# A change to a kernel

A Trainium2 kernel in Tile for eight cores. Each change is traced through the code before it is run; then its result is given, and at the end why.

## The inputs

From the reference program:

~~~python
D_MODEL = 4096
BATCH = 1
SEQ = 256
DEPTH = 1
D_MIX = D_MODEL
D_POOL = D_MIX // 4
D_ATTN = D_MIX // 2
D_SSM = D_MIX - D_POOL - D_ATTN
POOL_WINDOWS = (2, 4, 8, 16)
N_POOL_GROUPS = len(POOL_WINDOWS)
POOL_GROUP = D_POOL // N_POOL_GROUPS
HEAD_DIM = 128
N_HEADS = D_ATTN // HEAD_DIM
Q_BLOCK = 128
SSM_GROUP = 16
N_SSM_GROUPS = D_SSM // SSM_GROUP
SSM_STATE = 64
D_IN = 2 * D_POOL + 4 * D_ATTN + 2 * D_SSM
EPS = 1e-6
kernel_name = "hybrid_pool_stickbreak_s5_parallel"
_SPLIT_SIZES = (D_POOL, D_POOL, D_ATTN, D_ATTN, D_ATTN, D_ATTN, D_SSM, D_SSM)
_SPLIT_OFFSETS = tuple(int(v) for v in np.cumsum(_SPLIT_SIZES)[:-1])
_drawn_inputs = setup_float32
def setup_float32(seed: int = 0) -> dict:
    key = jax.random.key(0)
    ks = jax.random.split(key, 20)
    f32 = jnp.float32
    nrm = lambda k, shape, s: jax.random.normal(k, shape, f32) * s
    n_idx = jnp.arange(SSM_STATE, dtype=f32)
    return {
        "x": jax.random.normal(ks[0], (BATCH, SEQ, D_MODEL), f32),
        "ln_g": 1.0 + nrm(ks[1], (DEPTH, D_MODEL), 0.02),
        "w_in": nrm(ks[2], (DEPTH, D_MODEL, D_IN), D_MODEL ** -0.5),
        "w_pool": nrm(ks[3], (DEPTH, N_POOL_GROUPS, POOL_GROUP, POOL_GROUP), POOL_GROUP ** -0.5),
        "pool_scale": 1.0 + nrm(ks[4], (DEPTH, D_POOL), 0.1),
        "lam_re": -0.5 + nrm(ks[5], (DEPTH, N_SSM_GROUPS, SSM_STATE), 0.01),
        "lam_im": math.pi * n_idx + nrm(ks[6], (DEPTH, N_SSM_GROUPS, SSM_STATE), 0.01),
        "log_dt": jax.random.uniform(ks[7], (DEPTH, N_SSM_GROUPS), f32,
                                     math.log(1e-3), math.log(1e-1)),
        "b_re": nrm(ks[8], (DEPTH, N_SSM_GROUPS, SSM_STATE, SSM_GROUP), (2 * SSM_GROUP) ** -0.5),
        "b_im": nrm(ks[9], (DEPTH, N_SSM_GROUPS, SSM_STATE, SSM_GROUP), (2 * SSM_GROUP) ** -0.5),
        "c_re": nrm(ks[10], (DEPTH, N_SSM_GROUPS, SSM_GROUP, SSM_STATE), (2 * SSM_STATE) ** -0.5),
        "c_im": nrm(ks[11], (DEPTH, N_SSM_GROUPS, SSM_GROUP, SSM_STATE), (2 * SSM_STATE) ** -0.5),
        "d_skip": nrm(ks[12], (DEPTH, D_SSM), 1.0),
        "w_glu": nrm(ks[13], (DEPTH, D_SSM, 2 * D_SSM), D_SSM ** -0.5),
        "b_glu": nrm(ks[14], (DEPTH, 2 * D_SSM), 0.01),
        "branch_g": 1.0 + nrm(ks[15], (DEPTH, D_MIX), 0.02),
        "w_out": nrm(ks[16], (DEPTH, D_MIX, D_MODEL), (2 * DEPTH * D_MIX) ** -0.5),
        "final_g": 1.0 + nrm(ks[17], (D_MODEL,), 0.02),
    }
def setup_float32(seed=0):
    import zlib
    import numpy as np
    out = dict(_drawn_inputs(seed))
    spreads = {}
    factors = {'ln_g': 4.689,
     'pool_scale': 2.977,
     'lam_re': 64.0,
     'lam_im': 41.112,
     'log_dt': 41.944,
     'b_re': 57.328,
     'b_im': 57.784,
     'c_re': 58.176,
     'c_im': 58.624,
     'b_glu': 29.004,
     'branch_g': 20.529,
     'final_g': 8.168}
    for name, (base, spread) in spreads.items():
        noise = np.random.default_rng([zlib.crc32(name.encode()), seed]).standard_normal(out[name].shape)
        drawn = base * np.exp(spread * noise) if base else spread * noise
        out[name] = __import__('jax').numpy.asarray(drawn.astype(out[name].dtype))
    for name, factor in factors.items():
        out[name] = (out[name] * factor).astype(out[name].dtype)
    return out
def setup_inputs():
    return {k: jnp.asarray(v).astype(jnp.bfloat16) for k, v in setup_float32(0).items()}
~~~

## The kernel

This version passes the check below. Parts that the changes do not touch are left out, as marked.

~~~python
import numpy as np
import ml_dtypes
from contextlib import ExitStack
from concourse import bass, mybir, replica_groups
from concourse.libnrt import PhysicalAddress, get_dma_mask_from_physical
N_CORES = 8
EPS = 1e-6
ACT = mybir.ActivationFunctionType
ALU = mybir.AluOpType
AX = mybir.AxisListType
BF = mybir.dt.bfloat16
F32 = mybir.dt.float32
EN = mybir.EngineType
SHARD = ("core_a", "core_b", "hbm")
PAIRED = ("core_b", "hbm", "core_a")
def blk(c):
    return 2 * (c % 4) + c // 4
def input_shard_spec():
    return {
        "w_out": (None, None, SHARD),
        "pool_scale": (None, PAIRED),
        "d_skip": (None, PAIRED),
# ... lines 23 to 32 left out
def _consts():
    i = np.arange(128)
    parity = np.stack([((i // 16) % 2 == 0), ((i // 16) % 2 == 1)], axis=1).astype(np.float32)
    band = np.zeros((4, 256, 256), np.float32)
    for g, w in enumerate((2, 4, 8, 16)):
        for l in range(256):
            lo = max(0, l - w + 1)
            band[g, lo : l + 1, l] = 1.0 / min(l + 1, w)
            band[g, l, l] -= 1.0
    return parity.astype(ml_dtypes.bfloat16), band.astype(ml_dtypes.bfloat16)
class Peers:
    def __init__(self, arm):
        self.arm = arm
        self.rank = arm.logical % N_CORES
        self.base = arm.logical - self.rank
    def phys(self, rank):
        return replica_groups.logical_to_physical_core_id(self.base + rank, self.arm.node_id_4)
    def send(self, cc, rank, out, in_, sem):
        dst = self.phys(rank)
        pa = PhysicalAddress.from_phys(dst, node_id=self.arm.node_id_4)
        cc.remote_dma(out, in_, remote_sem=sem, pid=pa.pnc, routing_id=pa.rid,
                      dma_engine_mask=get_dma_mask_from_physical(self.arm.pa.phys, dst))
    def inc(self, src, dst):
        return bin(get_dma_mask_from_physical(self.phys(src), self.phys(dst))).count("1")
def kernel(tc, ins, outs):
    nc = tc.nc
    V, S, G, T, SP = nc.vector, nc.scalar, nc.gpsimd, nc.tensor, nc.sync
# ... lines 60 to 62 left out
    groups = [list(range(N_CORES))]
    x = ins["x"]
    w_in = ins["w_in"]
    with ExitStack() as es:
        pool = es.enter_context(tc.sbuf_pool(name="sb", bufs=1))
        psA = es.enter_context(tc.psum_pool(name="psA", bufs=3))
        psT = es.enter_context(tc.psum_pool(name="psT", bufs=2))
        psM = es.enter_context(tc.psum_pool(name="psM", bufs=3))
        es.enter_context(tc.manual_schedule(engines={EN.PE, EN.DVE, EN.Activation, EN.Pool}))
        def sb(shape, dt, name):
            return pool.tile(shape, dt, name=name, tag=name)
        def acc(name):
            return psA.tile([128, 512], F32, name=name, tag="acc")
        def misc(name):
            return psM.tile([128, 512], F32, name=name, tag="misc")
        def tps(name):
            return psT.tile([128, 1024], BF, name=name, tag="tp")
        def tpf(name):
            return psT.tile([128, 512], F32, name=name, tag="tp")
        m1 = sb([128, 256], BF, "m1")
        xsl = sb([128, 2, 2, 128], BF, "xsl")
        xsw = sb([128, 2, 2, 128], BF, "xsw")
        pl = sb([128, 256], BF, "pl")
        psw = sb([128, 2, 256], BF, "psw")
        r1 = sb([128, 8, 256], BF, "r1")
        m2 = sb([128, 256 + 6], F32, "m2")
        r2 = sb([128, 8, 256 + 6], F32, "r2")
        m2b = m2[:, 0:256].bitcast(BF)
        r2b = r2[:].bitcast(BF)
        m3 = [sb([128, 256], BF, f"m3{h}") for h in range(2)]
        gsl = sb([128, 2, 256], BF, "gsl")
        gsw = sb([128, 2, 256], BF, "gsw")
        m4 = [sb([128, 258], F32, f"m4{t}") for t in range(2)]
        xn = pool.tile([128, 2, 4096], BF, name="xn", tag="xn")
        xv = x[0].rearrange("(t p) d -> p t d", p=128)
        def load_x(j):
            SP.dma_start(out=xn[:, :, j * 512:(j + 1) * 512], in_=xv[:, :, j * 512:(j + 1) * 512])
        load_x(0)
        apid = S.partition_id()
        lrows = sb([32, 128], BF, "lrows")
        SP.dma_start(out=lrows[:], in_=ins["ln_g"][0].rearrange("(r c) -> r c", c=128))
        pid = SP.partition_id()
        pblk = (pid % 4) * 2 + pid // 4
        identt = sb([128, 128], BF, "identt")
        ident = identt[:]
        G.memset(ident, 0.0)
        G.affine_select(out=ident, in_=ident, pattern=[[-1, 128]], compare_op=ALU.not_equal, fill=1.0, base=0, channel_multiplier=1)
        rows = sb([10, 128], BF, "rows")
        G.dma_start(out=rows[0:4, :], in_=ins["lam_re"][0].rearrange("(j q) p -> j (q p)", q=2))
        G.dma_start(out=rows[4:8, :], in_=ins["lam_im"][0].rearrange("(j q) p -> j (q p)", q=2))
        ldt = sb([4, 2], BF, "ldt")
        G.dma_start(out=ldt[:], in_=ins["log_dt"][0].rearrange("(j q) -> j q", q=2))
        G.dma_start(out=rows[8:9, :], in_=ins["pool_scale"][:, :])
        G.dma_start(out=rows[9:10, :], in_=ins["d_skip"][:, :])
        tim = sb([128, 256], F32, "tim")
        G.iota(tim[:], [[1, 256]], base=0, channel_multiplier=0, allow_small_or_imprecise_dtypes=True)
# ... lines 119 to 125 left out
        G.dma_start(out=parity[:], in_=const_d[:, :])
# ... lines 127 to 131 left out
        eye32 = sb([128, 128], F32, "eye32")
        G.tensor_copy(eye32[:], ident)
        def triangle(out, inside, fill, above):
            G.memset(out, inside)
            sign = 1 if above else -1
            G.affine_select(out=out, in_=out, pattern=[[sign, 128]], compare_op=ALU.is_gt if above else ALU.is_ge,
                            fill=fill, base=0, channel_multiplier=-sign)
# ... lines 139 to 147 left out
        ang = pool.tile([128, 4, 256], F32, name="ang", tag="ang")[:]
        kk = pool.tile([128, 4, 256], F32, name="kk", tag="kk")[:]
        paced = []
        def pace(inst, depth):
            if len(paced) >= depth:
                tc.add_manual_dep(inst.ins, paced[-depth].ins.name,
                                  mybir.DependencyInfo(mybir.DependencyClass.Sync, mybir.DependencyReason.DATA),
                                  reason="short DMA queues beside the exchanges")
            paced.append(inst)
        wt = {}
        wqk = pool.tile([128, 2, 32, 256], BF, name="wqk", tag="wqk")
        def load_w(name, first, width, chunk):
            t = wqk[:, "qk".index(name)] if name in ("q", "k") else (
                pool.tile([128, 32, 256], BF, name="w_" + name, tag="w256", bufs=2))
            wt[name] = t
            def one(c, eng=SP, first=first):
                return eng.dma_start(
                    out=t[:, c * chunk:(c + 1) * chunk, :],
                    in_=w_in[0, c * chunk * 128:(c + 1) * chunk * 128, bass.ds(first, width)]
                    .rearrange("(t p) n -> p t n", p=128),
                )
            return one
        def load_all(name, first, width, ch, depth):
            ld = load_w(name, first, width, ch)
            for j in range(32 // ch):
                pace(ld(j), depth)
# ... lines 174 to 180 left out
        for j in range(8):
            pace(lq(j), 4)
            pace(lk(j), 4)
            if j == 3:
                band = sb([128, 2, 256], BF, "band")
                SP.dma_start(out=band[:], in_=band_d[bass.ds(pid % 4, 1), :, :].rearrange("o (t p) l -> p (o t) l", p=128))
                rowsL = sb([6, 128], BF, "rowsL")
                SP.dma_start(out=rowsL[0:1, :], in_=ins["branch_g"][:, bass.ds(pblk * 128, 128)])
                SP.dma_start(out=rowsL[1:2, :], in_=ins["branch_g"][:, bass.ds(pblk * 128 + 3072, 128)])
                SP.dma_start(out=rowsL[2:4, :], in_=ins["branch_g"][0, bass.ds(pid * 256 + 1024, 256)].rearrange("(r c) -> r c", c=128))
                SP.dma_start(out=rowsL[4:5, :], in_=ins["b_glu"][:, bass.ds(pblk * 128, 128)])
                SP.dma_start(out=rowsL[5:6, :], in_=ins["b_glu"][:, bass.ds(pblk * 128 + 1024, 128)])
        load_all("v", pid * 256 + 6144, 256, 4, 4)
        load_all("g", (pid // 4) * (11264 - 1024) + (pid % 4) * 256 + 1024, 256, 4, 6)
        wpool = sb([128, 2, 128], BF, "wpool")
        SP.dma_start(out=wpool[:], in_=ins["w_pool"][0, 0].rearrange("(t p) d -> p t d", p=128))
        wglu = sb([128, 8, 2, 128], BF, "wglu")
        for i in range(2):
            pace(SP.dma_start(out=wglu[:, :, i, :], in_=ins["w_glu"][0, :, bass.ds(pblk * 128 + 1024 * i, 128)].rearrange("(t p) n -> p t n", p=128)), 4)
        load_all("ag", pid * 256 + 8192, 256, 4, 4)
        fg = sb([128, 512], BF, "fg")
        SP.dma_start(out=fg[:], in_=ins["final_g"][:].partition_broadcast(128))
        wo = pool.tile([128, 32, 512], BF, name="wo", tag="wqk")
        wov = ins["w_out"][0].rearrange("(t p) n -> p t n", p=128)
        for first, step in ((0, 1), (4, 1), (24, 1), (28, 1), (8, 2), (16, 2), (9, 2), (17, 2)):
            for a in (first, first + 2 * step):
                kts = slice(a, a + step + 1, step)
                pace(SP.dma_start(out=wo[:, kts, :], in_=wov[:, kts, :]), 4)
        junkA = sb([128, 512], BF, "junkA")
        junkV = sb([128, 512], BF, "junkV")
        warmt = sb([128, 256], BF, "warmt")
        warm = warmt[:]
        V.memset(warm, 0.0)
        epsh = sb([128, 8], F32, "epsh")
        V.memset(epsh[:], -0.5)
        epsn = sb([128, 16], F32, "epsn")
        V.memset(epsn[:], EPS / 16)
        onesf = sb([128, 128], F32, "onesf")
        V.memset(onesf[:], 1.0)
        halfpi = sb([128, 1], F32, "halfpi")
        V.memset(halfpi[:], float(np.float32(np.pi / 2)))
        tload = sb([128, 1], F32, "tload")
        S.activation(tload[:], halfpi[:], ACT.Exp)
        ones1 = sb([128, 1], BF, "ones1")
        V.memset(ones1[:], 1.0)
        dpid = V.partition_id()
        wps = misc("warm")
        def warmup(n):
            for _ in range(n):
                T.matmul(wps[:, 0:256], warm[:, 0:128], warm, start=True, stop=True, skip_group_check=True)
        warmup(12)
        xT = sb([128, 32, 256], BF, "xT")
        ssx = sb([128, 2, 8], F32, "ssx")
        lng = sb([128, 32], F32, "lng")
        accX = acc("accX")
        def transposes(j):
            halves = [tps(f"xt{j}"), misc(f"xs{j}")[:].bitcast(BF)]
            if j == 0:
                lps = misc("lps")[:, 0:32].bitcast(BF)
                T.transpose(lps[:, 0:32], lrows[:, :], ident[0:32, 0:32])
                V.tensor_copy(lng[:], lps[:, 0:32])
            for i in range(4):
                for t in range(2):
                    T.transpose(halves[i // 2][:, (i % 2 * 2 + t) * 128:(i % 2 * 2 + t + 1) * 128],
                                xn[:, t, (j * 4 + i) * 128:(j * 4 + i + 1) * 128], ident)
            for i in range(2):
                kt = j * 4 + i
                V.tensor_scalar(xT[:, kt, :], halves[0][:, i * 256:(i + 1) * 256], lng[:, kt:kt + 1], None, ALU.mult)
                S.activation(xT[:, kt + 2, :], halves[1][:, i * 256:(i + 1) * 256], ACT.Copy, scale=lng[:, kt + 2:kt + 3])
        def squares(j):
            S.activation(junkA[:], xn[:, 0, j * 512:(j + 1) * 512], ACT.Square, accum_out=ssx[:, 0, j:j + 1])
            V.scalar_tensor_tensor(junkV[:], xn[:, 1, j * 512:(j + 1) * 512], 1.0, xn[:, 1, j * 512:(j + 1) * 512],
                                   ALU.mult, ALU.mult, accum_out=ssx[:, 1, j:j + 1])
        def pu(j):
            for i in range(4):
                kt = j * 4 + i
                for t in range(2):
                    T.matmul(accX[:, t * 256:(t + 1) * 256], xT[:, kt, t * 128:(t + 1) * 128], wt["pu"][:, kt, :],
                             start=(kt == 0 and t == 0), stop=(kt == 31), skip_group_check=True)
# ... lines 260 to 265 left out
        def s4(n):
            return sb([128, 4], F32, "s4" + n)[:]
        hx, th, f, k1, em, er, den, cr, ci, s1, c1, sn, cs, t1, t2 = (
            s4(n) for n in ("hx", "th", "f", "k1", "em", "er", "den", "cr", "ci", "s1", "c1", "sn", "cs", "t1", "t2"))
        MAGIC = 12582912.0
        TWO_PI = 2 * np.pi
        C1 = 6.28125
        C2 = float(np.float32(TWO_PI - C1))
        PI_S = 3.1415925
# ... lines 275 to 277 left out
        def s5_inputs(i):
            for q in range(2):
                V.tensor_copy(bnat[i][q * 64:(q + 1) * 64, :, q, :], bld[i][q * 64:(q + 1) * 64, :, :])
                V.tensor_scalar(cnat[i][:, q, :], cld[i][:], parity[:, q:q + 1], None, ALU.mult)
        def s5_columns(vps):
# ... lines 283 to 293 left out
            V.tensor_scalar(k1, k1, MAGIC, None, ALU.subtract)
            V.reciprocal(t2, t1)
            V.scalar_tensor_tensor(t1, k1, -C1, f, ALU.mult, ALU.add)
            V.scalar_tensor_tensor(em, th, 2.0, t2, ALU.mult, ALU.mult)
            V.scalar_tensor_tensor(t1, k1, -C2, t1, ALU.mult, ALU.add)
            V.tensor_scalar(er, em, 1.0, None, ALU.add)
            V.tensor_scalar(f, t1, 1.0 / TWO_PI, None, ALU.mult)
            S.activation(s1, f, ACT.Sin, scale=PI_S)
            S.activation(sn, f, ACT.Sin, scale=2 * PI_S)
        def s5_coef():
            V.scalar_tensor_tensor(c1, s1, -2.0, s1, ALU.mult, ALU.mult)
            V.tensor_tensor(t2, er, sn, ALU.mult)
            V.scalar_tensor_tensor(t1, c1, 1.0, em, ALU.add, ALU.mult)
            V.tensor_tensor(ci, t2, lr, ALU.mult)
            V.tensor_tensor(t1, t1, c1, ALU.add)
            V.tensor_tensor(cs, t2, li, ALU.mult)
            V.tensor_tensor(cr, t1, lr, ALU.mult)
            V.tensor_tensor(t2, t1, li, ALU.mult)
            V.tensor_tensor(cr, cr, cs, ALU.add)
            V.tensor_tensor(ci, ci, t2, ALU.subtract)
            V.tensor_tensor(cr, cr, den, ALU.mult)
            V.tensor_tensor(ci, ci, den, ALU.mult)
        xres = sb([128, 2, 512], BF, "xres")
        transposes(0)
        squares(0)
        warmup(3)
        pu(0)
        transposes(1)
        squares(1)
        for j in range(1, 8):
            if j < 7:
                transposes(j + 1)
                squares(j + 1)
            if j == 4:
                V.tensor_copy(rowsB[:].rearrange("j (q p) -> j q p", q=2), ldt[:, :, None].to_broadcast([4, 2, 64]))
            if j >= 6:
                s5_inputs(j - 6)
            pu(j)
        r3 = pool.tile([128, 8, 2, 256], BF, name="r3", tag="r3")
        exchanges = ExitStack()
        cc = exchanges.enter_context(tc.collective(replica_groups=groups, sems=7,
                                                   shared_outs=[r1[:], r2[:], r3[:], gsw[:], psw[:], xsw[:]]))
        e1, e2, e3a, e3b, eg, ep, ex = cc.sems
        accQ = acc("accQ")
        accK = acc("accK")
        def qk(lo, hi):
            for kt in range(lo, hi):
                for a, nm in ((accQ, "q"), (accK, "k")):
                    for h in range(2):
                        T.matmul(a[:, h * 256:(h + 1) * 256], wt[nm][:, kt, h * 128:(h + 1) * 128], xT[:, kt, :],
                                 start=(kt == 0 and h == 0), stop=(kt == 31), skip_group_check=True)
        ss2 = sb([128, 2], F32, "ss2")
        V.tensor_reduce(ss2[:], ssx[:], AX.X, ALU.add)
        rs = sb([128, 2], F32, "rs")
        ms2 = sb([128, 2], F32, "ms2")
        V.tensor_scalar(ms2[:], ss2[:], 1.0 / 4096, EPS, ALU.mult, ALU.add)
        G.tensor_tensor(rs[:], ms2[:], epsh[:, 0:2], ALU.pow)
        def halves_of(a, t):
            return a[:, t * 256:(t + 1) * 256].rearrange("p (h c) -> p h c", h=2)
        V.tensor_scalar(xsl[:, :, 0, :], halves_of(accX, 0), rs[:, 0:1], None, ALU.mult)
        S.activation(xsl[:, :, 1, :], halves_of(accX, 1), ACT.Copy, scale=rs[:, 1:2])
        for arm in tc.SwitchCoreId([EN.Pool]):
            me = Peers(arm)
            r, branch = me.rank, me.rank // 4
            for h in range(2):
                me.send(cc, r % 4 + 4 * h, xsw[:, branch], xsl[:, h], ex)
            cc.wait_inc(ex, me.inc(r % 4, r) + me.inc(r % 4 + 4, r), acquire=[xsw[:]])
        V.tensor_copy(xres[:], xn[:, :, bass.ds(dpid * 512, 512)])
        vps = misc("vps")[:, 0:32].bitcast(BF)
        T.transpose(vps[:, 0:10], rows[:, :], ident[0:10, 0:10])
        T.transpose(vps[:, 10:14], rowsB[:, :], ident[0:4, 0:4])
        s5_columns(vps)
        qk(0, 8)
        BT = sb([128, 2, 128], BF, "BT")
        CT = sb([128, 2, 128], F32, "CT")
# ... lines 369 to 374 left out
        for i in range(4):
            V.tensor_scalar(ang[:, i, :], tim[:], f[:, i:i + 1], None, ALU.mult)
        V.tensor_scalar(kk, ang, MAGIC, MAGIC, ALU.add, ALU.subtract)
        V.tensor_tensor(ang, ang, kk, ALU.subtract)
        qk(8, 10)
        uT = sb([128, 256], BF, "uT")
# ... lines 381 to 389 left out
        for arm in tc.SwitchCoreId([EN.Pool]):
            me = Peers(arm)
            r = me.rank
            for peer in (r % 4, r % 4 + 4):
                me.send(cc, peer, psw[:, r // 4, :], pl[:], ep)
            cc.wait_inc(ep, me.inc(r % 4, r) + me.inc(r % 4 + 4, r), acquire=[psw[:]])
        rsw = sb([128, 2, 128], F32, "rsw")
        for t in range(2):
# ... lines 398 to 411 left out
        ssm = pool.tile([128, 16, 2, 256], BF, name="ssm", tag="xn")
        states = {}
        def bu(j):
            bp = tpf(f"bu{j}")
            for i in range(2):
                T.matmul(bp[:, i * 256:(i + 1) * 256], BT[32 * j:32 * j + 32, i, :], uT[32 * j:32 * j + 32, :],
                         start=(i == 0), stop=True, skip_group_check=True)
            S.activation(ssm[:, j].rearrange("p i t -> p (i t)"), bp[:], ACT.Copy)
# ... lines 420 to 435 left out
        def yj(j):
            for i in range(2):
                T.matmul(yps[32 * j:32 * j + 32, 0:256], Cc[i][:, 32 * j:32 * j + 32], states[j][:, i, :],
                         start=(i == 0), stop=(i == 1), skip_group_check=True)
# ... lines 440 to 467 left out
        def vproj(lo, hi):
            for kt in range(lo, hi):
                for t in range(2):
                    T.matmul(accV[:, t * 256:(t + 1) * 256], xT[:, kt, t * 128:(t + 1) * 128], wt["v"][:, kt, :],
                             start=(kt == 0 and t == 0), stop=(kt == 31), skip_group_check=True)
# ... lines 473 to 487 left out
        for t in range(2):
            S.activation(v[:, t, :], accV[:, t * 256:(t + 1) * 256], ACT.Copy, scale=rs[:, t:t + 1])
        def proj_cm(a, name, h, lo, hi, first):
            for kt in range(lo, hi):
                T.matmul(a[:, h * 256:(h + 1) * 256], wt[name][:, kt, h * 128:(h + 1) * 128], xT[:, kt, :],
                         start=(kt == 0 and first), stop=(kt == 31), skip_group_check=True)
        with exchanges:
# ... lines 495 to 511 left out
            n = cc.remote_dma_broadcast_einops(r1[:], m1[:], remote_sem=e1, repeat="R p f -> S p R f")
            cc.wait_inc(e1, n, acquire=[r1[:]])
            proj_cm(accG, "g", 0, 14, 32, True)
            vpl = misc("vpl")[:, 0:8].bitcast(BF)
            T.transpose(vpl[:, 0:6], rowsL[:, :], ident[0:6, 0:6])
            vecL = sb([128, 6], F32, "vecL")
# ... lines 518 to 521 left out
            hbg = sb([128, 1], F32, "hbg")
            V.tensor_scalar(hbg[:], bg, 0.5, None, ALU.mult)
            yaps = tpf("yaps")
            for h in range(2):
                T.matmul(yaps[:, h * 256:(h + 1) * 256], v[:, 0, h * 128:(h + 1) * 128], wts[h][:, 0:256],
                         start=(h == 0), stop=False, skip_group_check=True)
                T.matmul(yaps[:, h * 256 + 128:(h + 1) * 256], v[:, 1, h * 128:(h + 1) * 128], wts[h][:, 256:384],
                         start=False, stop=True, skip_group_check=True)
            proj_cm(accG, "g", 1, 0, 32, False)
            yagl = pool.tile([128, 2, 2, 256], F32, name="yagl", tag="ang")
            yat, gl = yagl[:, 0], yagl[:, 1]
            V.tensor_copy(yat.rearrange("p h q -> p (h q)"), yaps[:])
            sqa = sb([128, 2, 256], BF, "sqa")
            S.activation(sqa[:], yat, ACT.Square)
            r4w = pool.tile([128, 2, 8, 258], F32, name="r4w", tag="w256", bufs=2)
            G.memset(r4w[:], 0.0)
            V.tensor_tensor(gl, accG[:].rearrange("p (h t) -> p h t", h=2), rsb[:, None, :].to_broadcast([128, 2, 256]), ALU.mult)
            S.activation(gsl[:], gl, ACT.Silu)
            for arm in tc.SwitchCoreId([EN.Pool]):
                me = Peers(arm)
                r, branch = me.rank, me.rank // 4
                for h in range(2):
                    me.send(cc, r % 4 + 4 * h, gsw[:, branch, :], gsl[:, h, :], eg)
                cc.wait_inc(eg, me.inc(r % 4, r) + me.inc(r % 4 + 4, r), acquire=[gsw[:]])
            mps = misc("mps")
            for i in range(2):
                T.matmul(mps[:, 0:256], wpool[:, i, :], psw[:, i, :], start=(i == 0), stop=(i == 1))
            ypl = sb([128, 256], F32, "ypl")
            V.tensor_scalar(ypl[:], mps[:, 0:256], pscale, None, ALU.mult)
            sqp = sb([128, 256], BF, "sqp")
            S.activation(sqp[:], ypl[:], ACT.Square)
            gps = misc("gps")
            for i in (1, 0):
                for r in range(8):
                    T.matmul(gps[:, i * 256:(i + 1) * 256], wglu[:, blk(r), i, :], r1[:, r, :],
                             start=(r == 0 and i == 1), stop=(r == 7), skip_group_check=True)
            sgt = sb([128, 256], F32, "sgt")
            S.activation(sgt[:], gps[:, 256:512], ACT.Tanh, scale=0.5, bias=hbg[:])
            V.tensor_scalar(sgt[:], sgt[:], 0.5, 0.5, ALU.mult, ALU.add)
            yss = sb([128, 256], F32, "yss")
            V.scalar_tensor_tensor(yss[:], gps[:, 0:256], bv, sgt[:], ALU.add, ALU.mult)
            sqs = sb([128, 256], BF, "sqs")
            S.activation(sqs[:], yss[:], ACT.Square)
            V.scalar_tensor_tensor(m2b[:, 0:256], ypl[:], g_pool, gsw[:, 0, :], ALU.mult, ALU.mult)
            V.scalar_tensor_tensor(m2b[:, 256:512], yss[:], g_ssm, gsw[:, 1, :], ALU.mult, ALU.mult)
            accA = [acc(f"accA{h}") for h in range(2)]
            def agate(h, lo, hi):
                for kt in range(lo, hi):
                    T.matmul(accA[h][:, 0:256], wt["ag"][:, kt, h * 128:(h + 1) * 128], xT[:, kt, :], start=(kt == 0), stop=(kt == 31))
            def agate_out(h):
                gla = pool.tile([128, 256], F32, name=f"gla{h}", tag="gla", bufs=2)
                V.tensor_tensor(gla[:], accA[h][:, 0:256], rsb[:], ALU.mult)
                sla = pool.tile([128, 256], F32, name=f"sla{h}", tag="sla", bufs=2)
                S.activation(sla[:], gla[:], ACT.Silu)
                V.scalar_tensor_tensor(m3[h][:], yat[:, h, :], g_attn[h], sla[:], ALU.mult, ALU.mult)
                return cc.remote_dma_broadcast_einops(r3[:, :, h, :], m3[h][:], remote_sem=(e3a, e3b)[h], repeat="R p f -> S p R f")
            agate(0, 0, 16)
            ssp = misc("ssp")
            for t in range(2):
                tsl = slice(t * 128, (t + 1) * 128)
                T.matmul(ssp[:, t * 3:t * 3 + 1], sqp[:, tsl], ones1[:], start=(t == 0), stop=True, skip_group_check=True)
                T.matmul(ssp[:, t * 3 + 1:t * 3 + 2], sqs[:, tsl], ones1[:], start=False, stop=True, skip_group_check=True)
                for h in range(2):
                    T.matmul(ssp[:, t * 3 + 2:t * 3 + 3], sqa[:, h, tsl], ones1[:], start=False, stop=(h == 1), skip_group_check=True)
            V.tensor_copy(m2[:, 256:262], ssp[:, 0:6])
            n2 = cc.remote_dma_broadcast_einops(r2[:], m2[:], remote_sem=e2, repeat="R p f -> S p R f")
            agate(0, 16, 32)
            n3a = agate_out(0)
            cc.wait_inc(e2, n2, acquire=[r2[:]])
            sst = sb([128, 6], F32, "sst")
            V.tensor_reduce(sst[:], r2[:, :, 256:262].rearrange("p r c -> p c r"), AX.X, ALU.add)
            scl = sb([128, 2, 3], F32, "scl")
            sstv = sst[:].rearrange("p (t b) -> p t b", t=2)
            V.tensor_scalar(scl[:, :, 0:2], sstv[:, :, 0:2], 1.0 / 1024, EPS, ALU.mult, ALU.add)
            V.tensor_scalar(scl[:, :, 2:3], sstv[:, :, 2:3], 1.0 / 2048, EPS, ALU.mult, ALU.add)
            bsc = sb([128, 6], F32, "bsc")
            agate(1, 0, 32)
            G.tensor_tensor(bsc[:], scl[:].rearrange("p t b -> p (t b)"), epsh[:, 0:6], ALU.pow)
            n3b = agate_out(1)
            cc.wait_inc(e3a, n3a, acquire=[r3[:, :, 0, :]])
            cc.wait_inc(e3b, n3b, acquire=[r3[:, :, 1, :]])
        r4 = [r4w[:, t] for t in range(2)]
        r4b = [r.bitcast(BF) for r in r4]
        fin2 = pool.tile([128, 2, 8, 512], BF, name="fin2", tag="xn")
        ot = pool.tile([128, 2, 512], F32, name="o", tag="kk")
        o = [ot[:, t, :] for t in range(2)]
        ALL = slice(0, 512)
        with tc.collective(replica_groups=groups, sems=2, shared_outs=[r4w[:]]) as ce:
            def proj(bank, src, cols):
                for i, (l, kt) in enumerate(src):
                    T.matmul(bank[:, cols], l, wo[:, kt, cols], start=(i == 0), stop=(i == len(src) - 1), skip_group_check=True)
            def attn(t):
                return [(r3[:, r, h, t * 128:(t + 1) * 128], 8 + 2 * r + h) for h in range(2) for r in range(8)]
            def pooled(t):
                return [(r2b[:, r, t * 128:(t + 1) * 128], blk(r)) for r in range(8)]
            def ssmed(t):
                return [(r2b[:, r, 256 + t * 128:256 + (t + 1) * 128], 24 + blk(r)) for r in range(8)]
            def add(t, bank, b, prev, cols):
                V.scalar_tensor_tensor(o[t][:, cols], bank[:, cols], bsc[:, t * 3 + b:t * 3 + b + 1], prev[:, cols], ALU.mult, ALU.add)
            V.memset(m4[0][:, 256:257], 0.0)
            S.activation(tload[:], halfpi[:], ACT.Sqrt)
            ssq = sb([128, 2], F32, "ssq")
            def send(t, cols, ss, sent=0):
                S.activation(junkA[:, cols], o[t][:, cols], ACT.Square, accum_out=ss)
                words = slice(cols.start // 2, cols.stop // 2)
                V.tensor_tensor(m4[t][:, words].bitcast(BF), o[t][:, cols], fg[:, cols], ALU.mult)
                if sent:
                    words = slice(words.start, 258)
                for arm in tc.SwitchCoreId([EN.Pool]):
                    me = Peers(arm)
                    me.send(ce, 0, r4w[:, t, me.rank, words], m4[t][:, words], ce.sems[t])
                    if sent and me.rank == 0:
                        ce.wait_inc(ce.sems[t], sum(me.inc(r, 0) for r in range(N_CORES)) * sent, acquire=[r4[t]])
            rst = [sb([128, 1], F32, f"rst{t}") for t in range(2)]
            def final_scale(t):
                fs = sb([128, 1], F32, f"fs{t}")
                fsj = sb([128, 8, 2], F32, f"fsj{t}")
                V.scalar_tensor_tensor(fsj[:], r4[t][:, :, 256:258], 1.0 / 4096,
                                       epsn[:].rearrange("p (r h) -> p r h", h=2), ALU.mult, ALU.add, accum_out=fs[:])
                S.activation(rst[t][:], fs[:], ACT.Sqrt)
                V.reciprocal(rst[t][:], rst[t][:])
            def store(t, first, last):
                fin, src = fin2[:, t, first:last], r4b[t][:, first:last, 0:512]
                V.tensor_scalar(fin, src, rst[t][:], None, ALU.mult)
                SP.dma_start(out=outs[0][0, t * 128:(t + 1) * 128, first * 512:last * 512], in_=fin.rearrange("p r c -> p (r c)"))
            op = [acc("op0"), acc("op1")]
            os0 = acc("os0")
            def pool_part(t):
                proj(op[t], pooled(t), ALL)
                add(t, op[t], 0, xres[:, t, :], ALL)
            def ssm_part(t):
                proj(os0, ssmed(t), ALL)
                add(t, os0, 1, o[t], ALL)
            pool_part(0)
            ssm_part(0)
            oa0 = misc("oa0")
            proj(oa0, attn(0), ALL)
            add(0, oa0, 2, o[0], ALL)
            send(0, ALL, m4[0][:, 257:258], 1)
            pool_part(1)
            C = [slice(0, 256), slice(256, 384), slice(384, 512)]
            os1 = [misc("os1a"), misc("os1b"), misc("os1c")]
            oa1 = [tpf("oa1a"), tpf("oa1b"), acc("oa1c")]
            for i in range(3):
                proj(os1[i], ssmed(1), C[i])
                add(1, os1[i], 1, o[1], C[i])
                proj(oa1[i], attn(1), C[i])
                add(1, oa1[i], 2, o[1], C[i])
                send(1, C[i], ssq[:, i:i + 1] if i < 2 else m4[1][:, 257:258], 3 * (i == 2))
                if i == 0:
                    final_scale(0)
                if i == 1:
                    store(0, 0, 2)
                    V.tensor_tensor(m4[1][:, 256:257], ssq[:, 0:1], ssq[:, 1:2], ALU.add)
            store(0, 2, 4)
            store(0, 4, 6)
            store(0, 6, 8)
            final_scale(1)
            store(1, 0, 1)
            store(1, 1, 2)
            store(1, 2, 4)
            store(1, 4, 6)
            store(1, 6, 8)
~~~

## The check

Each version is built for the chip and then run in the instruction-level simulator with its race detector on. The run must end, and the outputs must be finite and agree with the reference within bounds. A version can fail by a data race, a semaphore race, a deadlock, NaN or inf, wrong values, a read of memory that it has not written, or a refusal by the build. The simulator fills memory that was never written with NaN and refuses most reads of bytes that still belong to an earlier tile. Tile gives a tile its slot at its first write; tiles of one tag take their slots in the order in which the code first writes them, while other ready work may be reordered; a deadlock over slots is found when the kernel is built.

## Change 1, to the kernel above

~~~diff
--- before.py
+++ after.py
@@ -85,14 +85,14 @@
         pl = sb([128, 256], BF, "pl")
         psw = sb([128, 2, 256], BF, "psw")
         r1 = sb([128, 8, 256], BF, "r1")
-        m2 = sb([128, 256 + 6], F32, "m2")
-        r2 = sb([128, 8, 256 + 6], F32, "r2")
+        m2 = sb([128, 256 + 10], F32, "m2")
+        r2 = sb([128, 8, 256 + 10], F32, "r2")
         m2b = m2[:, 0:256].bitcast(BF)
         r2b = r2[:].bitcast(BF)
         m3 = [sb([128, 256], BF, f"m3{h}") for h in range(2)]
         gsl = sb([128, 2, 256], BF, "gsl")
         gsw = sb([128, 2, 256], BF, "gsw")
-        m4 = [sb([128, 258], F32, f"m4{t}") for t in range(2)]
+        m4 = [sb([128, 258 if g == 0 else 130], F32, f"m4{g}") for g in range(3)]
         xn = pool.tile([128, 2, 4096], BF, name="xn", tag="xn")
         xv = x[0].rearrange("(t p) d -> p t d", p=128)
         def load_x(j):
@@ -200,6 +200,12 @@
         load_all("ag", pid * 256 + 8192, 256, 4, 4)
         fg = sb([128, 512], BF, "fg")
         SP.dma_start(out=fg[:], in_=ins["final_g"][:].partition_broadcast(128))
+        fgw = sb([128, 256], BF, "fgw")
+        xrw = sb([128, 2, 256], BF, "xrw")
+        for h in range(2):
+            SP.dma_start(out=fgw[h * 64:(h + 1) * 64, :], in_=ins["final_g"][h * 256:(h + 1) * 256].partition_broadcast(64))
+            SP.dma_start(out=xrw[h * 64:(h + 1) * 64, :, :],
+                         in_=x[0, 128:256, bass.ds(pid * 512 + h * 256, 256)].rearrange("(g t) c -> t g c", g=2))
         wo = pool.tile([128, 32, 512], BF, name="wo", tag="wqk")
         wov = ins["w_out"][0].rearrange("(t p) n -> p t n", p=128)
         for first, step in ((0, 1), (4, 1), (24, 1), (28, 1), (8, 2), (16, 2), (9, 2), (17, 2)):
@@ -211,10 +217,11 @@
         warmt = sb([128, 256], BF, "warmt")
         warm = warmt[:]
         V.memset(warm, 0.0)
-        epsh = sb([128, 8], F32, "epsh")
+        epsh = sb([128, 9], F32, "epsh")
         V.memset(epsh[:], -0.5)
-        epsn = sb([128, 16], F32, "epsn")
-        V.memset(epsn[:], EPS / 16)
+        epsn = sb([128, 2, 16], F32, "epsn")
+        V.memset(epsn[:, 0, :], EPS / 16)
+        V.memset(epsn[:, 1, :], EPS / 32)
         onesf = sb([128, 128], F32, "onesf")
         V.memset(onesf[:], 1.0)
         halfpi = sb([128, 1], F32, "halfpi")
@@ -313,10 +320,10 @@
             V.tensor_tensor(ci, ci, t2, ALU.subtract)
             V.tensor_tensor(cr, cr, den, ALU.mult)
             V.tensor_tensor(ci, ci, den, ALU.mult)
-        xres = sb([128, 2, 512], BF, "xres")
+        xres = sb([128, 512], BF, "xres")
         transposes(0)
         squares(0)
-        warmup(3)
+        warmup(1)
         pu(0)
         transposes(1)
         squares(1)
@@ -358,7 +365,7 @@
             for h in range(2):
                 me.send(cc, r % 4 + 4 * h, xsw[:, branch], xsl[:, h], ex)
             cc.wait_inc(ex, me.inc(r % 4, r) + me.inc(r % 4 + 4, r), acquire=[xsw[:]])
-        V.tensor_copy(xres[:], xn[:, :, bass.ds(dpid * 512, 512)])
+        V.tensor_copy(xres[:], xn[:, 0, bass.ds(dpid * 512, 512)])
         vps = misc("vps")[:, 0:32].bitcast(BF)
         T.transpose(vps[:, 0:10], rows[:, :], ident[0:10, 0:10])
         T.transpose(vps[:, 10:14], rowsB[:, :], ident[0:4, 0:4])
@@ -533,8 +540,10 @@
             V.tensor_copy(yat.rearrange("p h q -> p (h q)"), yaps[:])
             sqa = sb([128, 2, 256], BF, "sqa")
             S.activation(sqa[:], yat, ACT.Square)
-            r4w = pool.tile([128, 2, 8, 258], F32, name="r4w", tag="w256", bufs=2)
-            G.memset(r4w[:], 0.0)
+            r4a = pool.tile([128, 8, 258], F32, name="r4a", tag="w256", bufs=2)
+            r4g = [sb([128, 8, 130], F32, f"r4g{g}") for g in range(2)]
+            for r in [r4a] + r4g:
+                G.memset(r[:], 0.0)
             V.tensor_tensor(gl, accG[:].rearrange("p (h t) -> p h t", h=2), rsb[:, None, :].to_broadcast([128, 2, 256]), ALU.mult)
             S.activation(gsl[:], gl, ACT.Silu)
             for arm in tc.SwitchCoreId([EN.Pool]):
@@ -577,108 +586,133 @@
                 return cc.remote_dma_broadcast_einops(r3[:, :, h, :], m3[h][:], remote_sem=(e3a, e3b)[h], repeat="R p f -> S p R f")
             agate(0, 0, 16)
             ssp = misc("ssp")
-            for t in range(2):
-                tsl = slice(t * 128, (t + 1) * 128)
-                T.matmul(ssp[:, t * 3:t * 3 + 1], sqp[:, tsl], ones1[:], start=(t == 0), stop=True, skip_group_check=True)
-                T.matmul(ssp[:, t * 3 + 1:t * 3 + 2], sqs[:, tsl], ones1[:], start=False, stop=True, skip_group_check=True)
+            def sums(rows, col, tok, first):
+                for b, parts in enumerate(([sqp[:, tok]], [sqs[:, tok]], [sqa[:, 0, tok], sqa[:, 1, tok]])):
+                    for i, part in enumerate(parts):
+                        T.matmul(ssp[rows, col + b:col + b + 1], part, ones1[:], start=(first and b == 0), stop=(i == len(parts) - 1),
+                                 skip_group_check=True)
+            sums(slice(0, 128), 0, slice(0, 128), True)
+            for g in range(2):
                 for h in range(2):
-                    T.matmul(ssp[:, t * 3 + 2:t * 3 + 3], sqa[:, h, tsl], ones1[:], start=False, stop=(h == 1), skip_group_check=True)
-            V.tensor_copy(m2[:, 256:262], ssp[:, 0:6])
+                    sums(slice(h * 64, h * 64 + 64), 3 + 3 * g, slice(128 + 64 * g, 192 + 64 * g), False)
+            V.tensor_copy(m2[:, 256:265], ssp[:, 0:9])
             n2 = cc.remote_dma_broadcast_einops(r2[:], m2[:], remote_sem=e2, repeat="R p f -> S p R f")
             agate(0, 16, 32)
             n3a = agate_out(0)
             cc.wait_inc(e2, n2, acquire=[r2[:]])
-            sst = sb([128, 6], F32, "sst")
-            V.tensor_reduce(sst[:], r2[:, :, 256:262].rearrange("p r c -> p c r"), AX.X, ALU.add)
-            scl = sb([128, 2, 3], F32, "scl")
-            sstv = sst[:].rearrange("p (t b) -> p t b", t=2)
+            sst = sb([128, 9], F32, "sst")
+            V.tensor_reduce(sst[:], r2[:, :, 256:265].rearrange("p r c -> p c r"), AX.X, ALU.add)
+            scl = sb([128, 3, 3], F32, "scl")
+            sstv = sst[:].rearrange("p (t b) -> p t b", t=3)
             V.tensor_scalar(scl[:, :, 0:2], sstv[:, :, 0:2], 1.0 / 1024, EPS, ALU.mult, ALU.add)
             V.tensor_scalar(scl[:, :, 2:3], sstv[:, :, 2:3], 1.0 / 2048, EPS, ALU.mult, ALU.add)
-            bsc = sb([128, 6], F32, "bsc")
+            bsc = sb([128, 9], F32, "bsc")
             agate(1, 0, 32)
-            G.tensor_tensor(bsc[:], scl[:].rearrange("p t b -> p (t b)"), epsh[:, 0:6], ALU.pow)
+            G.tensor_tensor(bsc[:], scl[:].rearrange("p t b -> p (t b)"), epsh[:, 0:9], ALU.pow)
             n3b = agate_out(1)
             cc.wait_inc(e3a, n3a, acquire=[r3[:, :, 0, :]])
             cc.wait_inc(e3b, n3b, acquire=[r3[:, :, 1, :]])
-        r4 = [r4w[:, t] for t in range(2)]
-        r4b = [r.bitcast(BF) for r in r4]
-        fin2 = pool.tile([128, 2, 8, 512], BF, name="fin2", tag="xn")
-        ot = pool.tile([128, 2, 512], F32, name="o", tag="kk")
-        o = [ot[:, t, :] for t in range(2)]
-        ALL = slice(0, 512)
-        with tc.collective(replica_groups=groups, sems=2, shared_outs=[r4w[:]]) as ce:
-            def proj(bank, src, cols):
+        r4 = [r4a, r4g[0], r4g[1]]
+        r4b = [r[:].bitcast(BF) for r in r4]
+        width = [512, 256, 256]
+        token = [slice(0, 128), slice(128, 192), slice(192, 256)]
+        fin2 = pool.tile([128, 8, 1024], BF, name="fin2", tag="xn")
+        fins = [fin2[:, :, 0:512], fin2[:, :, 512:768], fin2[:, :, 768:1024]]
+        ot = pool.tile([128, 1024], F32, name="o", tag="kk")
+        o = [ot[:, 0:512], ot[:, 512:768], ot[:, 768:1024]]
+        resid = [xres[:], xrw[:, 0, :], xrw[:, 1, :]]
+        gain = [fg[:], fgw[:], fgw[:]]
+        pair = sb([128, 2, 64], F32, "pair")
+        V.memset(m4[0][:, 256:257], 0.0)
+        V.memset(m4[1][:, 128:129], 0.0)
+        for h in range(2):
+            V.tensor_tensor(pair[:, h, :], eye32[:, 0:64], eye32[:, 64:128], ALU.add)
+        S.activation(tload[:], halfpi[:], ACT.Sqrt)
+        with tc.collective(replica_groups=groups, sems=3, shared_outs=[r[:] for r in r4]) as ce:
+            def proj(bank, g, src, cols):
                 for i, (l, kt) in enumerate(src):
-                    T.matmul(bank[:, cols], l, wo[:, kt, cols], start=(i == 0), stop=(i == len(src) - 1), skip_group_check=True)
-            def attn(t):
-                return [(r3[:, r, h, t * 128:(t + 1) * 128], 8 + 2 * r + h) for h in range(2) for r in range(8)]
-            def pooled(t):
-                return [(r2b[:, r, t * 128:(t + 1) * 128], blk(r)) for r in range(8)]
-            def ssmed(t):
-                return [(r2b[:, r, 256 + t * 128:256 + (t + 1) * 128], 24 + blk(r)) for r in range(8)]
-            def add(t, bank, b, prev, cols):
-                V.scalar_tensor_tensor(o[t][:, cols], bank[:, cols], bsc[:, t * 3 + b:t * 3 + b + 1], prev[:, cols], ALU.mult, ALU.add)
-            V.memset(m4[0][:, 256:257], 0.0)
-            S.activation(tload[:], halfpi[:], ACT.Sqrt)
-            ssq = sb([128, 2], F32, "ssq")
-            def send(t, cols, ss, sent=0):
-                S.activation(junkA[:, cols], o[t][:, cols], ACT.Square, accum_out=ss)
+                    flags = dict(start=(i == 0), stop=(i == len(src) - 1), skip_group_check=True)
+                    if g == 0:
+                        T.matmul(bank[:, cols], l, wo[:, kt, cols], **flags)
+                    else:
+                        for h in range(2):
+                            T.matmul(bank[h * 64:(h + 1) * 64, cols], l, wo[:, kt, h * 256 + cols.start:h * 256 + cols.stop], **flags)
+            def attn(g):
+                return [(r3[:, r, h, token[g]], 8 + 2 * r + h) for h in range(2) for r in range(8)]
+            def pooled(g):
+                return [(r2b[:, r, token[g]], blk(r)) for r in range(8)]
+            def ssmed(g):
+                return [(r2b[:, r, 256 + token[g].start:256 + token[g].stop], 24 + blk(r)) for r in range(8)]
+            def part(g, b, bank, cols=None):
+                cols = cols or slice(0, width[g])
+                proj(bank, g, (pooled, ssmed, attn)[b](g), cols)
+                prev = resid[g] if b == 0 else o[g]
+                V.scalar_tensor_tensor(o[g][:, cols], bank[:, cols], bsc[:, g * 3 + b:g * 3 + b + 1], prev[:, cols], ALU.mult, ALU.add)
+            def send(g, cols, waits):
+                last = cols.stop == width[g]
+                ss = width[g] // 2 + last
+                S.activation(junkA[:, cols], o[g][:, cols], ACT.Square, accum_out=m4[g][:, ss:ss + 1])
                 words = slice(cols.start // 2, cols.stop // 2)
-                V.tensor_tensor(m4[t][:, words].bitcast(BF), o[t][:, cols], fg[:, cols], ALU.mult)
-                if sent:
-                    words = slice(words.start, 258)
+                V.tensor_tensor(m4[g][:, words].bitcast(BF), o[g][:, cols], gain[g][:, cols], ALU.mult)
+                if last:
+                    words = slice(words.start, words.stop + 2)
                 for arm in tc.SwitchCoreId([EN.Pool]):
                     me = Peers(arm)
-                    me.send(ce, 0, r4w[:, t, me.rank, words], m4[t][:, words], ce.sems[t])
-                    if sent and me.rank == 0:
-                        ce.wait_inc(ce.sems[t], sum(me.inc(r, 0) for r in range(N_CORES)) * sent, acquire=[r4[t]])
-            rst = [sb([128, 1], F32, f"rst{t}") for t in range(2)]
-            def final_scale(t):
-                fs = sb([128, 1], F32, f"fs{t}")
-                fsj = sb([128, 8, 2], F32, f"fsj{t}")
-                V.scalar_tensor_tensor(fsj[:], r4[t][:, :, 256:258], 1.0 / 4096,
-                                       epsn[:].rearrange("p (r h) -> p r h", h=2), ALU.mult, ALU.add, accum_out=fs[:])
-                S.activation(rst[t][:], fs[:], ACT.Sqrt)
-                V.reciprocal(rst[t][:], rst[t][:])
-            def store(t, first, last):
-                fin, src = fin2[:, t, first:last], r4b[t][:, first:last, 0:512]
-                V.tensor_scalar(fin, src, rst[t][:], None, ALU.mult)
-                SP.dma_start(out=outs[0][0, t * 128:(t + 1) * 128, first * 512:last * 512], in_=fin.rearrange("p r c -> p (r c)"))
-            op = [acc("op0"), acc("op1")]
-            os0 = acc("os0")
-            def pool_part(t):
-                proj(op[t], pooled(t), ALL)
-                add(t, op[t], 0, xres[:, t, :], ALL)
-            def ssm_part(t):
-                proj(os0, ssmed(t), ALL)
-                add(t, os0, 1, o[t], ALL)
-            pool_part(0)
-            ssm_part(0)
-            oa0 = misc("oa0")
-            proj(oa0, attn(0), ALL)
-            add(0, oa0, 2, o[0], ALL)
-            send(0, ALL, m4[0][:, 257:258], 1)
-            pool_part(1)
-            C = [slice(0, 256), slice(256, 384), slice(384, 512)]
-            os1 = [misc("os1a"), misc("os1b"), misc("os1c")]
-            oa1 = [tpf("oa1a"), tpf("oa1b"), acc("oa1c")]
-            for i in range(3):
-                proj(os1[i], ssmed(1), C[i])
-                add(1, os1[i], 1, o[1], C[i])
-                proj(oa1[i], attn(1), C[i])
-                add(1, oa1[i], 2, o[1], C[i])
-                send(1, C[i], ssq[:, i:i + 1] if i < 2 else m4[1][:, 257:258], 3 * (i == 2))
-                if i == 0:
-                    final_scale(0)
-                if i == 1:
-                    store(0, 0, 2)
-                    V.tensor_tensor(m4[1][:, 256:257], ssq[:, 0:1], ssq[:, 1:2], ALU.add)
+                    me.send(ce, 0, r4[g][:, me.rank, words], m4[g][:, words], ce.sems[g])
+                    if me.rank == 0:
+                        for w, n in waits:
+                            ce.wait_inc(ce.sems[w], sum(me.inc(r, 0) for r in range(N_CORES)) * n, acquire=[r4[w][:]])
+            rst = [sb([128, 1], F32, f"rst{g}") for g in range(3)]
+            def mean_square(g):
+                fs = sb([128, 1], F32, f"fs{g}")
+                fsj = sb([128, 8, 2], F32, f"fsj{g}")
+                V.scalar_tensor_tensor(fsj[:], r4[g][:, :, width[g] // 2:width[g] // 2 + 2], 1.0 / 4096,
+                                       epsn[:, min(g, 1), :].rearrange("p (r h) -> p r h", h=2), ALU.mult, ALU.add, accum_out=fs[:])
+                if g == 0:
+                    S.activation(rst[g][:], fs[:], ACT.Sqrt)
+                else:
+                    both = misc(f"both{g}")
+                    T.matmul(both[:, 0:1], pair[:].rearrange("p h t -> p (h t)"), fs[:], start=True, stop=True, skip_group_check=True)
+                    S.activation(rst[g][:], both[:, 0:1], ACT.Sqrt)
+            def inverse(g):
+                V.reciprocal(rst[g][:], rst[g][:])
+            def store(g, first, last):
+                fin, src = fins[g][:, first:last, :], r4b[g][:, first:last, 0:width[g]]
+                V.tensor_scalar(fin, src, rst[g][:], None, ALU.mult)
+                dst = outs[0][0, token[g], first * 512:last * 512]
+                if g == 0:
+                    SP.dma_start(out=dst.rearrange("t (r c) -> t r c", c=512), in_=fin)
+                else:
+                    dst = dst.rearrange("t (r h c) -> h t r c", h=2, c=256)
+                    for h, eng in enumerate((SP, S)):
+                        eng.dma_start(out=dst[h], in_=fin[h * 64:(h + 1) * 64])
+            part(0, 0, acc("op0"))
+            part(0, 1, acc("os0"))
+            part(0, 2, misc("oa0"))
+            send(0, slice(0, 512), [(0, 1)])
+            part(1, 0, acc("op1"))
+            part(1, 1, misc("os1"))
+            part(1, 2, misc("oa1"))
+            send(1, slice(0, 256), [])
+            part(2, 0, tpf("op2"))
+            C = [slice(0, 128), slice(128, 256)]
+            part(2, 1, tpf("os2a"), C[0])
+            mean_square(0)
+            inverse(0)
+            part(2, 2, acc("oa2a"), C[0])
+            send(2, C[0], [(1, 1)])
+            store(0, 0, 2)
+            part(2, 1, acc("os2b"), C[1])
+            part(2, 2, acc("oa2b"), C[1])
+            send(2, C[1], [(2, 2)])
             store(0, 2, 4)
             store(0, 4, 6)
             store(0, 6, 8)
-            final_scale(1)
-            store(1, 0, 1)
-            store(1, 1, 2)
-            store(1, 2, 4)
-            store(1, 4, 6)
-            store(1, 6, 8)
+            mean_square(1)
+            inverse(1)
+            store(1, 0, 4)
+            store(1, 4, 8)
+            mean_square(2)
+            inverse(2)
+            store(2, 0, 4)
+            store(2, 4, 8)
~~~

### Trace

1. The diff, in order.
- `m2`, `r2`: 262 to 266 fp32 words a row. `m4`: two tiles of 258 to three of 258, 130, 130.
- New `fgw` [128,256], `xrw` [128,2,256], loaded on SP.
- `epsh` 8 to 9 columns; `epsn` [128,2,16], second row EPS/32.
- `xres` keeps only token half 0; `warmup(3)` becomes 1.
- `r4w` (tag `w256`) becomes `r4a` in that tag plus two own tiles `r4g`, all memset.
- `ssp`: six columns become nine, some on half the rows. `sst`, `scl`, `bsc` follow.
- Tail: group 0 is tokens 0–127; groups 1 and 2 are 64 tokens each, with column halves stacked on partitions. `ce` gets three semaphores; banks come from `acc`, `misc`, `tp`; a `pair` matmul is added; `S` issues some stores.

2. `m2`. Words 0–255 are written through `m2b[:, 0:256]` and `m2b[:, 256:512]`; `V.tensor_copy(m2[:, 256:265], ssp[:, 0:9])` writes nine more. The broadcast reads `m2[:]`, 266 words, so no printed line writes word 265. Who consumes it? It lands in `r2[:, r, 265]`. The reduce reads `r2[:, :, 256:265]`, and the projections read `r2b[:, r, 0:512]`, which is words 0–255. Word 265 reaches no arithmetic. The tile has its own tag, so no earlier tile's bytes lie there. A DMA does move four never-written bytes per partition; this stays as the main risk.

3. `ssp` flags. `sums(slice(0,128), 0, slice(0,128), True)` starts only at b=0, which clears the bank's bits in all four quadrants. Column 1 meets clear bits and overwrites; column 2 overwrites with `sqa[:,0]` and adds `sqa[:,1]`. For g=0, h=0 rows 0–63 take columns 3–5; h=1 gives rows 64–127 the same. g=1 takes columns 6–8. The Trainium skill's PSUM page says a write sets bits per quadrant and column, so the halves, two quadrants each, do not disturb each other. All 128 rows of columns 0–8 are written before the copy.

4. Scales. `sst` is (t b) with t=3, so row g of `scl` holds group g; `epsh[:, 0:9]` fits its nine columns. `bsc[:, g*3+b]` on partition h*64+t belongs to token 128+64(g-1)+t, matching the stacked layout.

5. `proj` for g=1. `l` is [128,64] and the outputs are `bank[0:64]` and `bank[64:128]`, legal starts for a 64-column result. Both halves use `start=(i == 0)` in one bank: does the h=1 start destroy the h=0 partial sum? The zero region covers only the written quadrants, 2–3 against 0–1, so it does not. Column tiles may share a bank, and no row tile is involved since K is 128. For C[1], h=1 the weights are `wo[:, kt, 384:512]`, in bounds.

6. Residual and gain. `xrw[h*64:(h+1)*64]` takes x rows 128–255 as (g t) with t=64, columns pid*512+h*256. Partition h*64+t, index g-1 is the right token and column. `fgw` repeats `final_g[h*256:(h+1)*256]` over 64 partitions. Both tiles are filled completely. `xres` from `xn[:, 0, ...]` serves only group 0.

7. `send` by hand. g=0: `ss`=257, words 0:258; word 256 is memset. g=1: `ss`=129, words 0:130; word 128 is memset. g=2, C[0]: `ss`=128, words 0:64; C[1]: `ss`=129, words 64:130. Every sent word of `m4` has a writer, and both partial sums travel in the last piece.

8. Semaphores of `ce`. Sem 0 gets one send per rank and is waited with n=1 in `send(0)`. Sem 1 gets one, waited as `(1, 1)` within `send(2, C[0])`. Sem 2 gets two, waited as `(2, 2)` only after both pieces. Could a wait pass on a subset? Each is for the full total of its own semaphore. Peers send without waiting for any arrival count of `ce`, and rank 0 places its own send before each wait, so no cycle appears.

9. Reads after the waits. `mean_square(0)` follows `send(0)`, `mean_square(1)` follows the second piece of group 2, and `mean_square(2)` comes last. Each `r4[w][:]` is acquired on rank 0 before use. On the other ranks the tiles hold the zeros of `G.memset(r[:], 0.0)`, giving sqrt(EPS) and a finite reciprocal. That memset precedes entry to `ce` in program order, as `r4w`'s did; the collective's own handshake is not printed.

10. Mean square. For g=0, 16 terms of EPS/16 give EPS. For g=1, 16 terms of EPS/32 give EPS/2 per half. `pair[p, h, t]` is 1 where p = t or p = t+64, so the matmul adds `fs[m%64]` and `fs[m%64+64]`, restoring EPS and the full square sum on both halves. `eye32` is written by `G.tensor_copy(eye32[:], ident)`. Both operands are fp32 in SBUF and the output is PSUM; ScalarE may read that.

11. PSUM slots. `acc` first writes: op0, os0, op1, oa2a, os2b, oa2b over three slots. oa2a takes a slot released by the vector read in `part(0, 0)`, several instructions earlier. `misc`: oa0, os1, oa1, both1, both2, each read promptly. `tp`: op2, os2a on two slots after `yaps`. Every release precedes the next claim in engine order, so no slot cycle exists.

12. SBUF. `fin2` is 16384 bytes as `xn` and `ssm` are; `ot` is 4096 as `kk` is; `r4a` is 8256 inside a 16384 slot. Net growth is about 9.6 KiB, chiefly `r4g` at 8320 bytes. The large printed tiles, those of 4 KiB and more, come near 136 KiB and the small ones leave ample room to 208 KiB, though unseen tiles prevent a total.

13. Stores. For g=1, first=0, last=4: `dst` is [64, 2048], rearranged to h, t, r, c = 2, 64, 4, 256; `fin[h*64:(h+1)*64]` is [64,4,256]. Shapes agree and the two halves write disjoint columns. `S.dma_start` is an HWDGE issue. The vector write precedes each store through Tile's tracking, and the three `fins` ranges of columns are disjoint.

14. Names. `r`, `g` and `h` are rebound in kernel scope, but the new functions take them as parameters or rebind them. `rows` and `part` inside `sums` are local. The reduced warmup only writes `wps`, and `tload` moves without a consumer.

15. Weighing. Layout, flags, semaphore counts and slots all close. The riskiest access is the broadcast of `m2[:]` with word 265 unwritten. It is a certain read on every schedule, and would be met as a never-written read if the transfer itself is policed. The line limiting its effect is `r2[:, :, 256:265]`, which keeps NaN from all arithmetic and from the output. The forecast is a pass, with a substantial reservation for that padding word.

Verdict before the run: it passes the check (chance of passing: 60 in 100).

### Result

The version read memory that it had not written, or went out of bounds.

~~~text
concourse.bass_interp.WorkerFailure: Worker process crashed during simulation: 1 (exit code 1), 2 (exit code 1), 3 (exit code 1), 5 (exit code 1), 6 (exit code 1), 7 (exit code 1)
Worker 1 raised RuntimeError: Attempt to read data for sbuf tensor m2_114 (id: 12) accessed memory that's partially uninitialized
(The other workers' errors are in this exception's `raised`, and on stderr.)
~~~

## Trying a fix

Steps 2 and 15 found it. The message's `m2_114` is `m2`, 266 words wide, whose word 265 has no writer; the broadcast reads `m2[:]`. It need not reach arithmetic: the transfer's own read is refused. A write to that padding word is missing.

~~~diff
--- before.py
+++ after.py
@@ -218,4 +218,5 @@
         warm = warmt[:]
         V.memset(warm, 0.0)
+        V.memset(m2[:, 265:266], 0.0)
         epsh = sb([128, 9], F32, "epsh")
         V.memset(epsh[:], -0.5)
~~~

The memset fills word 265; the `m2b` writes fill words 0 to 255 and the copy fills 256 to 264, so all 266 words sent are written. Nothing overwrites the zero, and no tile or count grows. Every word sent from `m4` already has a writer. The remaining risk is a fault in the new tail, such as the half-bank matmuls or the stores on two queues, which the crash hid. A pass is likelier than not. Chance of passing: 81 in 100.

The patched version passed the check.

The run confirms that the unwritten word was the fault and that the new tail, half-bank matmuls and two-queue stores included, passes in the simulator; the patched version was not run on a chip. The patch cures the read by giving word 265 a defined value. It gives up no part of the change and no overlap that the code shows, at the price of one Vector memset and a padding word that every core still broadcasts.

## Why change 1 failed

The deciding rule is the check's own, "a read of memory that it has not written"; the run before the patch shows that a DMA source falls under it. Before the change the widths agreed: 256 + 6 words were exactly those that `m2b` and the copy into `m2[:, 256:262]` filled.

On a chip (not run) the stray word would land in `r2[:, r, 265]`, which neither `r2[:, :, 256:265]` nor the projections read: only the checker objects.

The trace in hindsight. Step 2 found the exact place, "no printed line writes word 265", but kept it only as a risk because the word "reaches no arithmetic". That tests for NaN in the output, while the check separately fails a read of unwritten memory. Step 15 called it "a certain read on every schedule" and still forecast a pass, supposing without ground that a transfer might not be policed; the check's text names no exemption for a transfer.

Step 12 is also loose: an SBUF growth of "about 9.6 KiB". The two `r4g` tiles add 8320 bytes a partition, `xrw` 1024, `fgw` 512, `pair` 512, `r2` 128, the `m4` tiles 8 net, while `xres` gives back 1024 and the two `w256` slots, which the 16512-byte `r4w` used to size, give back 128 each. That is about 9.3 KiB with the small tiles and their padding, and the patched version, which adds no tile, fits.

Step 8 leans on rank 0 sending before its wait, but `wait_inc` holds no engine by default: later reads and writes of the acquired buffers wait for the count, and what rules out a cycle here is that those reads come after rank 0's own sends.

To carry over. When a change resizes a tile that is sent whole, compare its width with the union of its writes; an unwritten padding word that nobody uses downstream still fails the check when a send such as this `repeat=` broadcast reads it.
